# A change to a kernel

A Trainium2 kernel in raw Bass. Each change is traced through the code before it is run; then its result is given, and at the end why.

## The inputs

From the reference program:

~~~python
D_MODEL = 1024
BATCH = 1
SEQ = 256
DEPTH = 1
MIX = D_MODEL // 2
GM_CHUNK = 128
GM_GROUPS = 4
GM_GW = MIX // GM_GROUPS
CONV_WIDTH = 4
LRU_BLOCKS = 8
LRU_BW = MIX // LRU_BLOCKS
LRU_C = 8.0
N_HEADS = 8
HEAD_DIM = MIX // N_HEADS
N_KV = 2
HPG = N_HEADS // N_KV
CMP_LEN = 32
CMP_STRIDE = 16
SLC_LEN = 64
SLC_TOPN = 8
WIN = 512
Q_BLOCK = 128
NSA_Q = N_HEADS * HEAD_DIM
NSA_KV = N_KV * HEAD_DIM
POOL_WINDOWS = (2, 4, 8, 16)
POOL_GROUPS = len(POOL_WINDOWS)
POOL_GW = MIX // POOL_GROUPS
N_BRANCH = 4
N_GROUPS = 4
EXPERTS_PER_GROUP = 4
N_EXPERTS = N_GROUPS * EXPERTS_PER_GROUP
EXPERT_TOPK = 2
D_EXPERT = D_MODEL // 2
EPS = 1e-6
NEG_INF = -1e30
FORCE_SCORE = 1e6
IN_SPLITS = (MIX, MIX, MIX, MIX, NSA_Q, 6 * NSA_KV, 3 * N_HEADS, MIX, N_BRANCH * D_MODEL)
N_IN = sum(IN_SPLITS)
_gather_bg = jax.vmap(jax.vmap(_gather_blocks))
DEPTH_2 = 2
CHUNK = 64
HEAD_DIM_2 = 64
NORM_EPS = 1e-6
D_RWKV = D_MODEL // 2
N_RWKV_HEADS = D_RWKV // HEAD_DIM_2
D_CONV = D_MODEL // 2
def setup_inputs(seed=0):
    out = dict(first_inputs(seed))
    for name, value in second_inputs(seed + 1).items():
        if name != "x":
            out[name + "_2"] = value
    return out
def setup_inputs(seed=0):
    import zlib
    import numpy as np
    out = dict(_drawn_inputs(seed))
    spreads = {}
    factors = {'gm_norm_g': 8.0,
     'gm_b': 2.703,
     'lru_ba': 8.0,
     'lru_bx': 8.0,
     'cmp_pe': 8.0,
     'pool_scale': 2.914,
     'router_b_expert': 4.842,
     'a_lnx_g_2': 4.844,
     'a_lnx_b_2': 3.607,
     'b_ln_g_2': 3.477,
     'b_ln_b_2': 3.665,
     'c_q_norm_g_2': 7.591,
     'c_k_norm_g_2': 8.0,
     'router_b_group': 8.0}
    for name, (base, spread) in spreads.items():
        noise = np.random.default_rng([zlib.crc32(name.encode()), seed]).standard_normal(out[name].shape)
        drawn = base * np.exp(spread * noise) if base else spread * noise
        out[name] = jnp.asarray(drawn.astype(out[name].dtype))
    for name, factor in factors.items():
        out[name] = (out[name] * factor).astype(out[name].dtype)
    return out
~~~

## The kernel

This version passes the check below. Parts that the changes do not touch are left out, as marked.

~~~python
import numpy as np
import concourse.bass as bass
from concourse import mybir
from contextlib import ExitStack
FP32 = mybir.dt.float32
BF16 = mybir.dt.bfloat16
F32R = mybir.dt.float32r
ACT = mybir.ActivationFunctionType
ALU = mybir.AluOpType
AX = mybir.AxisListType
P = 128
D = 1024
T = 256
KD = D // P
# ... lines 15 to 17 left out
UNIT = 2048
UC = UNIT // KD
SPLIT = 3
RING = 5
# ... lines 22 to 38 left out
ARENA = 26368
SIDES_2 = ["gu", "kk", "kn", "bo"] + ["f"] + [f"hs{n}" for n in range(8)]
SCALE = HD ** -0.5
N_GRP = 4
GRP_STEPS = N_EXP // N_GRP * D_EXP // UC
MOE_PLACES = 3 * N_GRP * GRP_STEPS
N_TILES = N_GRP + 1
N_SLOT = N_TILES * P
HALF = N_TILES - 1
LAST_TILE = N_TILES - 2
# ... lines 49 to 51 left out
BESIDE = 3 * GRP_STEPS
# ... lines 53 to 56 left out
        if i is not None and (SIZE_OF[i], j) not in gate_at:
# ... lines 58 to 74 left out
    at, table = 0, {}
# ... lines 76 to 154 left out
    both = np.stack([g, u], 4).transpose(3, 0, 2, 1, 4, 5).reshape(-1, 2, P, UNIT)
# ... lines 156 to 163 left out
    both = np.stack([g, u], 4).transpose(3, 0, 2, 1, 4, 5).reshape(-1, 2, P, UNIT)
# ... lines 165 to 239 left out
def build(nc, x, gains, stream, small_1, cmp_w1, small_2, consts, slots, out):
    n_units = stream.shape[0]
    with ExitStack() as ctx:
# ... lines 243 to 245 left out
        def S(name):
            if name not in sems:
                sems[name] = ctx.enter_context(nc.semaphore("s_" + name))
            return sems[name]
        with nc.sbuf_tensor("ring_lo", [P, RING, UNIT], F32R) as ring_lo:
# ... lines 251 to 253 left out
        with nc.sbuf_tensor("late_1", [P, DEAD_1], F32R) as late_1:
            pass
        sm1 = sb("sm1", [P, W_1])
        sm2 = sb("sm2", [P, W_2])
        X = sb("X", [P, TT, D])
        with nc.sbuf_tensor("cmp_area", [P, 2 * 32 * HD], FP32) as cmp_area:
            pass
        with nc.sbuf_tensor("xg_2", [P, 2, KD, P], F32R) as xg_2:
            pass
        G = sb("G", [P, 2, D])
        with nc.sbuf_tensor("f_hi", [P, TT, D], F32R) as f_hi:
            pass
        H = sb("H", [P, KD, T])
        with nc.sbuf_tensor("f_lo", [P, TT, D], F32R) as f_lo:
            pass
# ... lines 269 to 272 left out
        xg_h = sb("xg_h", [P, KD, HD])
        hid_h = sb("hid_h", [P, 2, P])
        with nc.sbuf_tensor("arena", [P, ARENA], FP32) as arena:
            pass
        with nc.sbuf_tensor("arena_r", [P, ARENA], F32R) as arena_r:
            pass
        w_a = sb("w_a", [P, SPLIT, 2, UNIT], F32R)
        with nc.sbuf_tensor("xg", [P, 2, 2, KD, P], F32R) as xg:
            pass
        with nc.sbuf_tensor("h_route", [P, KD, T], FP32) as h_route:
            pass
        h_2 = sb("h_2", [P, 2, KD, T], F32R)
        w_b = sb("w_b", [P, SLOTS - SPLIT, 2, UNIT], F32R)
        with nc.sbuf_tensor("hid_m", [P, 2, 2, 2, P], F32R) as hid_m, nc.sbuf_tensor("place_m", [P, N_GRP, T], F32R) as place_m:
            pass
# ... lines 288 to 293 stand in the diff
        with nc.sbuf_tensor("ST", [P, TT, N_SLOT], F32R) as ST, nc.sbuf_tensor("sil_m", [P, UC], FP32) as sil_m, \
                nc.sbuf_tensor("mid_m", [P, 2, UC], FP32) as mid_m:
            pass
# ... lines 297 to 300 left out
        bank = [ctx.enter_context(nc.psum_tensor(f"bank{n}", [P, 512], FP32)) for n in range(8)]
        sums = bank[0:4]
        def C(name):
            a, w = OFF_C[name]
            return con[:, a:a + w]
# ... lines 306 to 365 left out
        g_max, k_max, rank, g_ofs, m1, m2, w1, w2, g_sum = (cut(2) for _ in range(9))
        g_exp, key, one_g, in_g, o1, o2, rest, tmp_8 = (tiles(cut(8), 2) for _ in range(8))
        count, size_at, first_at = (cut(4) for _ in range(3))
        larger = cut(16).rearrange("p (g h) -> p g h", g=4)
# ... lines 370 to 380 stand in the diff
        kkt, qt, kh, bh = (tiles(cut(MT * T), MT) for _ in range(4))
        bon, gup = (tiles(cut(MT * T), MT) for _ in range(2))
# ... lines 383 to 419 left out
        def small(at, width):
            return tiny[:, at:at + width]
# ... lines 422 to 439 left out
        FULL, unit = {}, 0
# ... lines 441 to 458 left out
        at = D_UNITS["moe"] + MOE_PLACES
# ... lines 460 to 468 left out
        GU0, SPLIT0, SLOT, PREV = {}, {}, {}, {}
# ... lines 470 to 510 left out
        for unit in (FULL["vs"][1] - 1, FULL["vw"][1] - 1):
# ... lines 512 to 515 left out
            s = SLOT[unit]
            return w_a[:, s, :, :] if s < SPLIT else w_b[:, s - SPLIT, :, :]
        def place_A(name, s):
# ... lines 519 to 535 stand in the diff
            return D_UNITS["moe"] + GATE_AT[SIZE_OF[i], j]
        def down_unit(s):
            i, j = SEQ[s]
            return D_UNITS["moe"] + DOWN_AT[SIZE_OF[i], j]
        def gated_at(s):
            i, j = SEQ[s]
            return ("m_pair", j + 1) if i == 0 else ("unit_used", used(gate_unit(s) + 1))
        def hidden_at(s):
            if SEQ[s][0] == HALF:
# ... lines 545 to 551 stand in the diff
        OUT_HI, OUT_LO = (("u0", "u1", "p0", "u2", "p1", "p2", "u3", "p3"), ("u0", "u1", "p0", "u2", "p1", "p2", "p3", "u3"))
        merged_hi, merged_lo = h_lo, f_lo[:, :, :].rearrange("p t (k n) -> p (t k) n", k=4)
        def merged_unit(n):
# ... lines 555 to 560 left out
        def blend_unit(n):
            unit = D_UNITS["ab_out"] + n
            return unit, (w_b[:, 0, 1, :], y_2[:, :, :].rearrange("p a n -> p (a n)"))[n]
# ... lines 564 to 623 left out
        AT = {}
# ... lines 625 to 631 left out
        def _(sp):
            group = {}
            def unit_at(u):
# ... lines 635 to 638 left out
                if size not in group:
                    sp.wait_ge(S("route_dve"), AT["by_size"])
# ... lines 641 to 650 left out
            sp.dma_start(X[:, 0, :], x[0:P, :]).then_inc(S("x"), 16)
            sp.dma_start(X[:, 1, :], x[P:T, :]).then_inc(S("x2"), 16)
# ... lines 653 to 665 left out
            for u in range(RING, n_units):
# ... lines 667 to 670 left out
                if u in gain_at:
                    name = gain_at[u]
                    if name == "ffn0":
                        sp.wait_ge(S("unit_used"), used(gate_unit(BESIDE + GRP_STEPS - 1) + 1))
# ... lines 675 to 681 left out
            for t in range(TT):
                for half in range(2):
                    d = slice(512 * half, 512 * half + 512)
                    sp.wait_ge(S("x_new"), new_rows("end", t, half))
                    sp.dma_start(out[t * P:(t + 1) * P, d], X[:, t, d]).then_inc(S("stored"), 16)
# ... lines 687 to 763 left out
        def _(act):
# ... lines 765 to 785 left out
            def split(name, n):
# ... lines 787 to 790 left out
                act.activation(w_slot(unit)[:, 0, :], ring[:, unit % RING, :], ACT.Copy).then_inc(S("w_hi"), 1)
# ... lines 792 to 816 left out
                    act.activation(h_route[:, 0:4, t * P:(t + 1) * P], tiles(bank[turn_bank("moe", t, 0)][:, :], 4), ACT.Copy)\
# ... lines 818 to 883 left out
            def turned_half(name, t, half):
                tok = slice(t * P, (t + 1) * P)
                ks, src = slice(4 * half, 4 * half + 4), tiles(bank[turn_bank(name, t, half)][:, :], 4)
                act.wait_ge(S("x_turned"), 4 * NB[name] + 2 * t + half + 1)
                if name == "ab":
                    act.activation(H[:, ks, tok], src, ACT.Copy).then_inc(S("h_32"), 1)
                else:
                    act.activation(h_hi[:, ks, tok], src, ACT.Copy).then_inc(S("h_hi"), 1)
# ... lines 892 to 954 left out
            def run_item(i):
# ... lines 956 to 977 left out
                if i == 5:
                    act.wait_ge(S("lam_dve"), AT["lam_abs"])
                    act.activation(lam_z, lam_t, ACT.Exp, scale=-1.0).then_inc(S("lam_act"), 1)
                    act.wait_ge(S("lam_dve"), AT["lam_u"])
                    act.activation(lam_l, lam_t, ACT.Ln).then_inc(S("lam_act"), 1)
                if i == 34:
                    act.wait_ge(S("lam_dve"), AT["log_a"])
                    act.activation(th_i[:, :, :], th_r[:, :, :], ACT.Tanh).then_inc(S("tanh_l"), 1)
                    act.activation(th_r[:, :, :], th_r[:, :, :], ACT.Exp).then_inc(S("decay"), 1)
                if i == 38:
                    act.wait_ge(S("lam_dve"), AT["e_ok"])
# ... lines 989 to 1007 left out
            post_moe()
            def sparse():
# ... lines 1010 to 1019 stand in the diff
                    act.activation(xg_h[:, :, :], tiles(bank[6][:, :], KD), ACT.Copy).then_inc(S("gat_hi"), 1)
                def y_high(i):
                    for half in range(2):
                        if i == 0:
                            act.wait_ge(S("m_pair"), GRP_STEPS + 1)
                        elif i == LAST_TILE and half == 0:
                            act.wait_ge(S("gathered"), LAST_HALF)
# ... lines 1027 to 1029 left out
                        act.activation(y_of(i)[:, 0, 512 * half:512 * half + 512], src[:, :], ACT.Copy).then_inc(S("y_hi"), 1)
                def y_half_high():
                    act.wait_ge(S("unit_used"), used(D_UNITS["moe"] + DOWN_AT[SIZE_OF[HALF], GRP_STEPS - 1]))
                    act.activation(y_of(HALF)[:, 0, :], bank[7][:, :], ACT.Copy).then_inc(S("y_hi"), 1)
                def silu(s):
                    i, j = SEQ[s]
                    wide = P if i == HALF else UC
                    if s == 0:
                        act.wait_ge(S("route_dve"), AT["rc_ok"])
                    act.wait_ge(S(gated_at(s)[0]), gated_at(s)[1])
                    act.activation(sil_m[:, 0:wide], bank[4][:, 0:wide], ACT.Silu, scale=rc[:, 6 * i + 4:6 * i + 5])\
                       .then_inc(S("m_silu"), 1)
                def hidden_high(s):
                    act.wait_ge(S("m_turned"), s + 1)
                    if SEQ[s][0] == HALF:
# ... lines 1045 to 1048 left out
                def places_out():
                    act.wait_ge(S("route_pe"), AT["placed"])
                    act.activation(place_m[:, 0:2, :], tiles(bank[2][:, :], 2), ACT.Copy)
                    act.activation(place_m[:, 2:4, :], tiles(bank[3][:, :], 2), ACT.Copy)
# ... lines 1053 to 1070 stand in the diff
                    if s == 23:
                        y_high(0)
                    if s == 24:
                        y_high(1)
                    if s == 25:
                        y_half_high()
                    if s == 33:
# ... lines 1078 to 1086 stand in the diff
                    silu(s)
                    if s == 1:
                        places_out()
                    for n in late:
                        split_at(n)
                hidden_high(SPARSE_STEPS - 1)
                y_high(LAST_TILE)
            def gated(name):
                last = STEPS[name] - 1
                def split_at(n):
                    at = in_order(name, n)
                    if at is not None:
                        split(*at)
                def silu(s, t):
# ... lines 1101 to 1106 left out
                    act.activation(sil[:, t, :], bank[4 + t][:, 0:UC], ACT.Silu, scale=rn[:, t:t + 1]).then_inc(S("silu"), 1)
                def hid_in(s, ts):
                    act.wait_ge(S("hid_turned"), TURN0[name] + s + ts.start + 1)
                    tok = slice(P * ts.start, P * ts.stop)
                    act.activation(hid_2[:, s % 2, :, 0, tok], tiles(bank[6][:, :], 2)[:, :, tok], ACT.Copy).then_inc(S("hid_hi"), 1)
                silu(0, 0)
                split(name, 3)
                split_at(4)
                silu(0, 1)
                split_at(5)
                for s in range(1, last):
                    silu(s, 0)
                    hid_in(s - 1, range(0, 2))
                    split_at(3 * s + 3)
# ... lines 1121 to 1156 left out
            act.activation(e_p[:, :, :], e_p[:, :, :], ACT.Exp).then_inc(S("exps"), 1)
            act.activation(e_n[:, :, :], cum_l[:, :, :], ACT.Exp, scale=-1.0).then_inc(S("exps"), 1)
# ... lines 1159 to 1171 left out
            act.activation(e_l[:, :, :], cum_l[:, :, :], ACT.Exp).then_inc(S("exps"), 1)
# ... lines 1173 to 1228 left out
            act.wait_ge(S("ln_dve"), AT["ln_centered"])
# ... lines 1230 to 1236 left out
            act.wait_ge(S("ln_dve"), AT["ln_scaled"])
# ... lines 1238 to 1258 left out
            for n in range(4):
# ... lines 1260 to 1265 left out
                if n == 2:
                    act.wait_ge(S("f_dve"), AT["f_abs"])
                    act.activation(fe[f_rows, :], fa[f_rows, :], ACT.Exp, scale=-1.0).then_inc(S("f_act"), 1)
                if n == 3:
                    act.wait_ge(S("f_dve"), AT["f_one"])
# ... lines 1271 to 1337 left out
        def _(dve):
# ... lines 1339 to 1343 left out
            def split(name, n):
                unit = split_unit(name, n)
                dve.wait_ge(S("w_hi"), SPLIT0[name] + n + 1)
                dve.tensor_tensor(w_slot(unit)[:, 1, :], ring[:, unit % RING, :], w_slot(unit)[:, 0, :].bitcast(FP32),
                                  ALU.subtract).then_inc(S("w_lo"), 1)
            def sum_half(name, t, half):
# ... lines 1350 to 1356 left out
                dve.tensor_tensor(F[:, t, d], sums[2 * t + half][:, :], G[:, 0, d], ALU.mult).then_inc(S("fg"), 1)
# ... lines 1358 to 1389 left out
            def turned_in(name, t):
                tok = slice(t * P, (t + 1) * P)
                for half in range(2):
                    ks, src = slice(4 * half, 4 * half + 4), tiles(bank[turn_bank(name, t, half)][:, :], 4)
                    dve.wait_ge(S("h_hi"), HI0[name] + 2 * t + half + 1)
                    dve.tensor_tensor(h_lo[:, ks, tok], src, h_hi[:, ks, tok].bitcast(FP32), ALU.subtract).then_inc(S("h_lo"), 1)
# ... lines 1396 to 1519 left out
            def lam_1():
                dve.wait_ge(S("lam_act"), AT["lam_z"])
                dve.tensor_scalar(lam_t, lam_z, 1.0, None, ALU.add).then_inc(S("lam_dve"), 1)
            def lam_2():
                dve.wait_ge(S("lam_act"), AT["lam_l"])
# ... lines 1525 to 1622 left out
                dve.tensor_copy(h_route[:, 4:8, t * P:(t + 1) * P], tiles(bank[turn_bank("moe", t, 1)][:, :], 4))\
# ... lines 1624 to 1632 left out
            def norm_moe():
                for t in range(TT):
                    dve.wait_ge(S(sums_ready("moe", t)[0]), sums_ready("moe", t)[1])
                    for half in range(2):
                        d = slice(512 * half, 512 * half + 512)
                        dve.tensor_tensor(X[:, t, d], sums[2 * t + half][:, :], X[:, t, d], ALU.add).then_inc(S("x_new"), 1)
# ... lines 1639 to 1644 left out
            def norm_experts():
                def rows_in(t):
                    for half, done in enumerate(("x_half", "x_moe")):
                        d = slice(512 * half, 512 * half + 512)
                        dve.wait_ge(S("scattered"), last_scattered(t, half))
                        dve.tensor_tensor(X[:, t, d], sums[2 * t + half][:, :], X[:, t, d], ALU.add).then_inc(S(done), 1)
                        dve.wait_ge(S("scattered"), last_scattered(TT - 1, half))
                        dve.wait_ge(S(done), t + 1)
                        dve.tensor_tensor(F[:, t, d], X[:, t, d], G[:, 1, d], ALU.mult).then_inc(S("hs"), 1)
# ... lines 1654 to 1711 left out
            def first_top(dst, src, top):
                link(dve.tensor_tensor(key, src, bc(top, 4), ALU.is_equal))
                link(dve.tensor_tensor(key, key, const_4("desc"), ALU.mult))
                link(dve.tensor_reduce(k_max, key, AX.X, ALU.max))
                return dve.tensor_tensor(dst, key, bc(k_max, 4), ALU.is_equal)
            def sparse():
# ... lines 1718 to 1725 stand in the diff
                    for half in range(2):
                        d = slice(512 * half, 512 * half + 512)
                        dve.wait_ge(S("y_hi"), Y_DONE[i] + half + 1)
                        src = bank[(half, 2 + half, 6 + half, 6 + half)[i]]
                        dve.tensor_tensor(y_of(i)[:, 1, d], src[:, :], y_of(i)[:, 0, d].bitcast(FP32), ALU.subtract)\
                           .then_inc(S("y_lo"), 1)
                def y_half_low():
# ... lines 1733 to 1743 stand in the diff
                    dve.wait_ge(S("m_silu"), s + 1)
                    dve.scalar_tensor_tensor(mid_m[:, s % 2, 0:wide], bank[4][:, wide:2 * wide], rc[:, e:e + 1], sil_m[:, 0:wide],
# ... lines 1746 to 1751 left out
                for t in range(TT):
                    dve.wait_ge(S("route_pe"), AT[f"lg_{t}"])
# ... lines 1754 to 1757 left out
                link(dve.tensor_reduce(g_max, gl, AX.X, ALU.max))
                first_top(one_g, gl, g_max).then_inc(S("route_dve"), 1)
                dve.tensor_tensor(g_exp, gl, bc(g_max, 4), ALU.subtract).then_inc(S("route_dve"), 1)
                dve.wait_ge(S("route_dve"), AT["one_g"])
# ... lines 1762 to 1765 left out
                for t in range(TT):
                    ins = dve.tensor_reduce(in_g[:, t, :], picked[:, t, :, :].rearrange("p g e -> p e g"), AX.X, ALU.add)
                link(ins)
                dve.wait_ge(S("route_pe"), AT["ranked"])
# ... lines 1770 to 1775 left out
                link(dve.tensor_reduce(size_at, larger, AX.X, ALU.add))
# ... lines 1777 to 1779 left out
                dve.tensor_copy(by_size[:, :], first_at).then_inc(S("route_dve"), 1)
                dve.wait_ge(S("route_dve"), AT["by_size"])
                link(dve.scalar_tensor_tensor(first_at, size_at, 1.0, size_at, ALU.is_ge, ALU.add))
                link(dve.tensor_tensor(tmp_8, one_g, first_at.unsqueeze(1).to_broadcast([P, 2, N_GRP]), ALU.mult))
                link(dve.tensor_reduce(g_ofs, tmp_8, AX.X, ALU.add))
                link(dve.tensor_scalar(g_ofs, g_ofs, float(P), None, ALU.mult))
                link(dve.tensor_tensor(tmp_8, tiles(bank[5][:, 0:8], 2), one_g, ALU.mult))
                link(dve.tensor_reduce(rank, tmp_8, AX.X, ALU.add))
                dve.wait_ge(S("slot_no"), 16)
                def place_tokens(t, a, z):
                    return dve.tensor_scalar(ST[:, t, a:z], slot_no[:, a:z], g_ofs[:, t:t + 1], rank[:, t:t + 1], ALU.subtract,
# ... lines 1791 to 1795 left out
                link(dve.tensor_reduce(m1, in_g, AX.X, ALU.max))
                link(first_top(o1, in_g, m1))
                link(dve.scalar_tensor_tensor(rest, o1, 2.0 * NEG, in_g, ALU.mult, ALU.add))
                link(dve.tensor_reduce(m2, rest, AX.X, ALU.max))
                dve.tensor_tensor(w2, m2, m1, ALU.subtract).then_inc(S("route_dve"), 1)
                link(first_top(o2, rest, m2))
                for n in range(4):
                    gather_lo(0, n)
                dve.wait_ge(S("route_act"), AT["rt_e"] + 1)
                link(dve.tensor_reduce(g_sum, g_exp, AX.X, ALU.add))
                link(dve.tensor_scalar(w1, w2, 1.0, None, ALU.add))
# ... lines 1807 to 1809 left out
                link(dve.tensor_tensor(w2, w2, w1, ALU.mult))
                link(dve.tensor_tensor(o1, o1, bc(w1, 4), ALU.mult))
                link(dve.tensor_tensor(o2, o2, bc(w2, 4), ALU.mult))
# ... lines 1813 to 1829 stand in the diff
                        y_low(1)
                    if s == 25:
                        y_half_low()
                    if s == 33:
# ... lines 1834 to 1849 stand in the diff
                hidden_low(SPARSE_STEPS - 1)
                split_at(len(MOE_SPLIT))
                y_low(LAST_TILE)
            def gated(name):
                last = STEPS[name] - 1
                def split_at(n):
                    at = in_order(name, n)
                    if at is not None:
                        split(*at)
# ... lines 1859 to 1862 left out
                def hid_left(s, ts):
                    n = TURN0[name] + s + ts.start + 1
                    dve.wait_ge(S("hid_hi"), n)
                    tok = slice(P * ts.start, P * ts.stop)
                    dve.tensor_tensor(hid_2[:, s % 2, :, 1, tok], tiles(bank[6][:, :], 2)[:, :, tok],
                                      hid_2[:, s % 2, :, 0, tok].bitcast(FP32), ALU.subtract).then_inc(S("hid_done"), 1)
                hid_made(0, 0)
                split(name, 3)
                split_at(4)
                hid_made(0, 1)
                split_at(5)
                for s in range(1, last):
                    hid_made(s, 0)
                    hid_left(s - 1, range(0, 2))
                    split_at(3 * s + 3)
                    hid_made(s, 1)
                    split_at(3 * s + 4)
                    split_at(3 * s + 5)
# ... lines 1881 to 2043 left out
            def spread(c):
# ... lines 2045 to 2057 left out
                dve.tensor_reduce(sums_c, ysq, AX.X, ALU.add).then_inc(S("gn_var"), 1)
# ... lines 2059 to 2064 left out
            def mixed(c):
                tok = slice(c * P, (c + 1) * P)
                dve.wait_ge(S("gn_out"), c + 1)
                link(dve.tensor_tensor(H[:, 0:MT, tok], H[:, 0:MT, tok], bon[:, :, tok], ALU.add))
                dve.tensor_tensor(H[:, 0:MT, tok], H[:, 0:MT, tok], gup[:, :, tok], ALU.mult).then_inc(S("y_rw"), 1)
            blend_low("u1")
            dve.wait_ge(S("ln_act"), AT["ln_mean"])
            dve.wait_ge(S("ln_dve"), AT["ln_conv"])
# ... lines 2073 to 2081 left out
            dve.wait_ge(S("ln_act"), AT["ln_root"])
            link(dve.reciprocal(rstd[:, :], rstd[:, :]))
            dve.wait_ge(S("ln_dve"), AT["ln_centered"])
# ... lines 2085 to 2117 left out
            def forget_2():
                dve.wait_ge(S("f_act"), AT["f_exp"])
                dve.tensor_scalar(fa[s, :], fe[s, :], 1.0, None, ALU.add).then_inc(S("f_dve"), 1)
            def forget_3():
                dve.wait_ge(S("f_dve"), AT["f_one"])
# ... lines 2123 to 2126 left out
            def forget_4():
                dve.wait_ge(S("f_dve"), AT["f_ratio"])
                dve.wait_ge(S("f_act"), AT["f_log"])
# ... lines 2130 to 2213 left out
        def _(pe):
# ... lines 2215 to 2238 left out
            def lo_ready(unit):
                pe.wait_ge(S(LO[unit][0]), LO[unit][1])
# ... lines 2241 to 2295 left out
            pe.wait_ge(S("w_hi"), 1)
# ... lines 2297 to 2459 left out
            def square(name, src, then, each):
                def part(t, n, ks=range(KD)):
                    tok, half = slice(t * P, (t + 1) * P), (n % 2) * UC
# ... lines 2463 to 2476 left out
            def w_out(t, n, ks):
                for k in ks:
# ... lines 2479 to 2483 left out
                    x_hi, x_lo = (x[:, k, t * P:(t + 1) * P] for x in (merged_hi, merged_lo))
                    ps = sums[2 * t + n][:, :]
                    pe.matmul(ps, x_hi, high, start=(k == 0), stop=False)
                    pe.matmul(ps, x_hi, low, start=False, stop=False)
                    ins = pe.matmul(ps, x_lo, high, start=False, stop=(k == KD - 1))
# ... lines 2489 to 2510 left out
            def sparse():
                keep_busy(5)
                pe.wait_ge(S("route_dve"), AT["one_g"])
                earlier, ones = C("gram")[:, 0:P], C("ones")
                pe.matmul(bank[5][:, 0:4], earlier, one_g[:, 0, :], start=True, stop=True)
                pe.matmul(bank[5][:, 4:8], earlier, one_g[:, 1, :], start=True, stop=False)
                pe.matmul(bank[5][:, 4:8], ones, one_g[:, 0, :], start=False, stop=True)
# ... lines 2518 to 2524 stand in the diff
                            if i == 0 and n == 0 and k == 0:
# ... lines 2526 to 2532 stand in the diff
                    pe.wait_ge(S("slots_ok"), 2 * TT)
                    for k in range(KD):
                        for t in range(TT):
                            for a, f in enumerate((f_hi, f_lo)):
                                ins = pe.matmul(bank[6][:, k * HD:(k + 1) * HD], f[:, t, k * P:(k + 1) * P],
                                                ST[:, t, N_GRP * P:N_GRP * P + HD], start=(t == 0 and a == 0),
                                                stop=(t == TT - 1 and a == 1))
                    ins.then_inc(S("gathered"), 1)
                def spread_weights(n):
                    if n == 0:
                        pe.wait_ge(S("route_dve"), AT["w_6"])
                    for t in range(TT):
                        ins = pe.matmul(bank[7][:, 6 * n:6 * n + 6], ST[:, t, n * P:(n + 1) * P].bitcast(FP32), w_6[:, t, :],
                                        start=(t == 0), stop=(t == TT - 1))
                    if n == N_TILES - 1:
                        ins.then_inc(S("route_pe"), 1)
                def gate_up(s, half):
# ... lines 2550 to 2561 stand in the diff
                    if i:
                        ins.then_inc(S("unit_used"), 1)
                    elif half == 1:
                        ins.then_inc(S("m_pair"), 1)
                def gate_up_half(s, half):
# ... lines 2567 to 2569 left out
                    for k in range(4):
                        for c in range(2):
                            ins = pe.matmul(bank[4][HD * c:HD * c + HD, 0:T], xg_h[:, 4 * half + k, :],
# ... lines 2573 to 2575 left out
                def down(s, fs=range(2)):
# ... lines 2577 to 2579 left out
                    lo_ready(down_unit(s))
# ... lines 2581 to 2583 left out
                    for n, (f, half) in enumerate(places):
                        x_hi, x_lo = (hid_m[:, s % 2, f, a, :] for a in range(2))
                        ps, d = bank[(half, 2 + half, 6 + half, 6 + half)[i]][:, :], slice(512 * half, 512 * half + 512)
                        pe.matmul(ps, x_hi, w[0][:, f, d], start=(j == 0 and f == 0), stop=False)
                        pe.matmul(ps, x_hi, w[1][:, f, d], start=False, stop=False)
                        ins = pe.matmul(ps, x_lo, w[0][:, f, d], start=False, stop=(j == GRP_STEPS - 1 and f == 1))
                        if s == SPARSE_STEPS - 1 and n == 1:
                            ins.then_inc(S("gathered"), 1)
                    if fs.stop == 2 and i:
                        ins.then_inc(S("unit_used"), 1)
                    elif j == GRP_STEPS - 1 and i == 0:
                        ins.then_inc(S("m_pair"), 1)
# ... lines 2596 to 2606 left out
                def turn(s):
                    pe.wait_ge(S("m_ok"), s + 1)
                    if s:
                        pe.wait_ge(S(hidden_at(s - 1)[0]), hidden_at(s - 1)[1])
                    for f in range(1 if SEQ[s][0] == HALF else 2):
                        ins = pe.transpose(bank[5][:, f * P:(f + 1) * P], mid_m[:, s % 2, f * P:(f + 1) * P], C("ident"))
# ... lines 2613 to 2638 stand in the diff
                                               ST[:, t, n * P:(n + 1) * P].bitcast(FP32), C("ident"))
                    ins.then_inc(S("route_pe"), 1)
                keep_busy(6)
                for n in range(4):
                    gather(0, n)
                gather_half()
                keep_busy(10, 4)
                for s, (i, j) in enumerate(SEQ):
# ... lines 2647 to 2653 stand in the diff
                    (gate_up_half if i == HALF else gate_up)(s, 1)
                    if s == 1:
                        turn_places()
                    if s == 2:
                        pe.wait_ge(S("route_act"), AT["place_ok"])
# ... lines 2659 to 2663 left out
                        turn(s)
                        down(s - 1, range(1, 2))
# ... lines 2666 to 2688 stand in the diff
                keep_busy(4, 5)
                scatter_last(1)
                x_turn("ffn0", 0)
            def gated(name, then):
                u0, g0, last = D_UNITS[name], GU0[name], STEPS[name] - 1
                turns = [TURN0[name]]
                def first_gate_up(t):
                    w = [parts(u0 + j, 4) for j in range(2)]
                    for j in range(2):
                        if t == 0:
                            lo_ready(u0 + j)
                        pe.wait_ge(S("h_hi"), HI0[name] + 2 * t + j + 1)
                        for k in range(4):
                            x_hi = h_hi[:, 4 * j + k, t * P:(t + 1) * P]
                            pe.matmul(bank[4 + t][:, :], x_hi, w[j][0][:, k, :], start=(j == 0 and k == 0), stop=False)
                            pe.matmul(bank[4 + t][:, :], x_hi, w[j][1][:, k, :], start=False, stop=False)
# ... lines 2705 to 2716 left out
                def gate_up(s, t):
                    pe.wait_ge(S("hid_ok"), 2 * (g0 + s - 1) + t + 1)
                    a = place_A(name, s)
                    for j in range(2):
# ... lines 2721 to 2723 left out
                        for k in range(4):
                            x_hi, x_lo = (x[:, 4 * j + k, t * P:(t + 1) * P] for x in (h_hi, h_lo))
# ... lines 2726 to 2743 left out
                def down(s, t, f, half):
                    w = parts(u0 + place_D(name, s), 2)
                    x_hi, x_lo = (hid_2[:, s % 2, f, a, t * P:(t + 1) * P] for a in range(2))
# ... lines 2747 to 2794 left out
            def ab_unit_tile(n, t, first=False):
                tok = slice(t * P, (t + 1) * P)
# ... lines 2797 to 2856 left out
            def rank_ones(c):
                tok = slice(c * P, (c + 1) * P)
# ... lines 2859 to 2870 left out
            for c in range(TT):
                tok = slice(c * P, (c + 1) * P)
# ... lines 2873 to 2963 left out
            for n in range(N_INV + 1):
# ... lines 2965 to 2980 left out
                if n == N_INV - 1:
                    mw_in(n)
                    solve(0)
                    pe.wait_ge(S("ln_dve"), AT["ln_conv"])
# ... lines 2985 to 2996 left out
            pe.wait_ge(S("ln_act"), AT["ln_sq"])
            ln_sums(T, ctmp)
            solve(1)
            pe.wait_ge(S("ln_act"), AT["ln_root"])
# ... lines 3001 to 3052 left out
            def c_part(i, t, half):
# ... lines 3054 to 3058 left out
                for k in range(4):
                    x_hi, x_lo = (x[:, 4 * half + k, t * P:(t + 1) * P] for x in (h_hi, h_lo))
# ... lines 3061 to 3068 left out
            def first_part(t):
                unit, ps = D_UNITS["c"], bank[c_bank(t)][:, :]
                w = [parts(unit + half, 4) for half in range(2)]
                for half in range(2):
                    lo_ready(unit + half)
                    pe.wait_ge(S("h_hi"), HI0["c"] + 2 * t + half + 1)
                    for k in range(4):
                        x_hi = h_hi[:, 4 * half + k, t * P:(t + 1) * P]
# ... lines 3077 to 3114 left out
            def gate_quarter(j):
                u, c, late = j // 4, j % 4 // 2, j % 2
# ... lines 3117 to 3162 left out
            def c_out(t, n, ks):
                if t == 0:
                    pe.wait_ge(S("f_lo"), TT + ks.stop)
                for k in ks:
# ... lines 3167 to 3170 left out
                    x_hi, x_lo = (x[:, k, t * P:(t + 1) * P] for x in (fo_hi, fo_lo))
# ... lines 3172 to 3224 left out
~~~

## The check

Each version is built for the chip and then run in the instruction-level simulator with its race detector on. The run must end, and the outputs must be finite and agree with the reference within bounds. A version can fail by a data race, a semaphore race, a deadlock, NaN or inf, wrong values, a read of memory that it has not written, or a refusal by the build. The simulator fills memory that was never written with NaN and refuses most reads of bytes that still belong to an earlier tile. The race detector takes semaphore waits and drains, with what follows from them, as order. Queue order serves between TensorE's matmuls and transposes, except in the row-tile case below; on another engine it does not order a compute instruction's write after an earlier compute instruction's read, whatever the distance. It also counts as data races, when nothing orders them, two engines on one PSUM bank and 32-partition quadrant, reads included; two matmuls from different row tiles of one tiling mode into one bank and quadrant; and two Pool instructions in which different Q7 cores both read or both write the same 16 partitions, the cores being counted from each operand's start partition. A wait on an engine's compute instruction covers its earlier compute instructions. Most reads of SBUF or PSUM bytes last written under another tensor's name are refused, padding included.

## Change 1, to the kernel above

~~~diff
--- before.py
+++ after.py
@@ -288,6 +288,8 @@
         hid_2 = sb("hid_2", [P, 2, 2, 2, T], F32R)
         with nc.sbuf_tensor("y_2", [P, 2, D], F32R) as y_2:
             pass
+        with nc.sbuf_tensor("xg_3", [P, 2, KD, P], F32R) as xg_3:
+            pass
         F = sb("F", [P, TT, D])
         with nc.sbuf_tensor("junk", [P, TT, 2 * D], BF16) as junk:
             pass
@@ -370,11 +372,11 @@
         picked = cut(32).rearrange("p (t g e) -> p t g e", t=2, g=4)
         w_6 = tiles(cut(12), 2)
         def tokens_of(i):
-            return (xg[:, 0, :, :, :], xg[:, 1, :, :, :], xg_2[:, :, :, :], xg[:, 1, :, :, :], xg_h)[i]
+            return (xg[:, 0, :, :, :], xg[:, 1, :, :, :], xg_2[:, :, :, :], xg_3[:, :, :, :])[i]
         def y_of(i):
             if i == HALF:
                 return late_1[:, 0:2 * 512].rearrange("p (a n) -> p a n", a=2)
-            return xg[:, 0, :, :, :].rearrange("p a k n -> p a (k n)") if i == 1 else y_2[:, :, :]
+            return xg[:, int(i in (0, LAST_TILE)), :, :, :].rearrange("p a k n -> p a (k n)")
         def place_of(i):
             return place_m[:, i, :] if i < N_GRP else late_1[:, 4 * MIX:4 * MIX + T]
         cut = Carve(arena, ARENA)
@@ -519,17 +521,18 @@
             return 3 * s - 1 if s else 0
         def place_D(name, s):
             return 3 * STEPS[name] - 1 if s == STEPS[name] - 1 else 3 * s + 4
-        GATHERED = {0: 0, HALF: 4, 2: 5, LAST_TILE: 9}
-        EVACUATED = {0: 0, 1: 4, HALF: 8, 2: 9, LAST_TILE: 13}
-        LOWERED = {0: 0, 1: 4, 2: 8, LAST_TILE: 12}
+        GATHERED = {0: 0, HALF: 4, 2: 5}
+        HALF_OUT, ALL_LOW = 9, 16
         Y_DONE = {0: 0, 1: 2, HALF: 4, 2: 5, LAST_TILE: 7}
-        LAST_HALF = 14
+        LAST_HALF = 10
+        def evacuated(i, n):
+            return (n + 1, 4 + n + 1, HALF_OUT + 2 * n + 1, HALF_OUT + 2 * n + 2)[i]
         def splits_of(s):
             if s >= BESIDE:
                 n = 3 * (s - BESIDE) + 27
                 return (n,), (n + 1, n + 2) if s < SPARSE_STEPS - 1 else (n + 1,)
             if s % 3 == 0:
-                return ((s + 2,), (s + 3,)) if s else ((), ())
+                return (s + 2,) if s else (), (s + 3,)
             return ((s + 3,) if s % 3 == 1 else (), (26,) if s == BESIDE - 1 else ())
         def gate_unit(s):
             i, j = SEQ[s]
@@ -545,7 +548,7 @@
                 return "m_hi", s + 1
             return "m_lo", sum(i != HALF for i, j in SEQ[:s + 1])
         def last_scattered(t, half):
-            return 4 + 2 * half + t + 1
+            return 2 * half + t + 1
         def out_unit(n):
             unit = D_UNITS["c_out"] + n
             return unit, w_a[:, 2 - 2 * (n // 2), n % 2, :], len(MG_ITEMS) + len(OUT_HI) + len(AB_PARTS) + n + 1
@@ -1010,10 +1013,10 @@
                 def split_at(n):
                     split(*(("moe", n) if n < len(MOE_SPLIT) else ("ffn0", n - len(MOE_SPLIT))))
                 def gather_hi(i, n):
-                    act.wait_ge(S("gathered"), GATHERED[0 if i == 1 else i] + n + 1)
-                    if i == 1:
-                        act.wait_ge(S("gat_lo"), n + 1)
-                    src = bank[6 if i == 2 else n][:, :].rearrange("p (k b c) -> p k b c", k=2, b=2)[:, :, int(i in (1, LAST_TILE)), :]
+                    act.wait_ge(S("gathered"), GATHERED[i - i % 2] + n + 1)
+                    if i % 2:
+                        act.wait_ge(S("gat_lo"), n + 1 if i == 1 else 8 + 2 * n + 1)
+                    src = bank[6 if i >= 2 else n][:, :].rearrange("p (k b c) -> p k b c", k=2, b=2)[:, :, int(i in (1, LAST_TILE)), :]
                     act.activation(tokens_of(i)[:, 0, 2 * n:2 * n + 2, :], src, ACT.Copy).then_inc(S("gat_hi"), 1)
                 def gather_half_out():
                     act.wait_ge(S("gathered"), GATHERED[HALF] + 1)
@@ -1053,18 +1056,18 @@
                     act.activation(place_of(HALF), bank[6][:, 0:T], ACT.Copy).then_inc(S("route_act"), 1)
                 act.wait_ge(S("route_dve"), AT["rt_1"])
                 act.activation(g_exp, g_exp, ACT.Exp).then_inc(S("route_act"), 1)
-                act.wait_ge(S("route_dve"), AT["rt_2"])
-                act.activation(w2, w2, ACT.Exp).then_inc(S("route_act"), 1)
-                act.activation(sil_m[:, 0:1], C("ones")[:, 0:1], ACT.Silu)
                 for n in range(4):
+                    if n == 2:
+                        act.wait_ge(S("route_dve"), AT["rt_2"])
+                        act.activation(w2, w2, ACT.Exp).then_inc(S("route_act"), 1)
                     gather_hi(0, n)
                 split_at(0)
                 for n in range(4):
                     gather_hi(1, n)
                 split_at(1)
                 gather_half_out()
+                act.activation(small(245, 1), C("ones")[:, 0:1], ACT.Silu)
                 split_at(2)
-                split_at(3)
                 for s, (i, j) in enumerate(SEQ):
                     if s:
                         hidden_high(s - 1)
@@ -1078,9 +1081,7 @@
                         y_high(2)
                     if 11 <= s < 15:
                         gather_hi(2, s - 11)
-                    if s in (29, 30):
-                        for n in (2 * s - 58, 2 * s - 57):
-                            gather_hi(LAST_TILE, n)
+                        gather_hi(LAST_TILE, s - 11)
                     early, late = splits_of(s)
                     for n in early:
                         split_at(n)
@@ -1718,8 +1719,8 @@
                 def split_at(n):
                     split(*(("moe", n) if n < len(MOE_SPLIT) else ("ffn0", n - len(MOE_SPLIT))))
                 def gather_lo(i, n):
-                    dve.wait_ge(S("gat_hi"), EVACUATED[i] + n + 1)
-                    src = bank[6 if i == 2 else n][:, :].rearrange("p (k b c) -> p k b c", k=2, b=2)[:, :, int(i in (1, LAST_TILE)), :]
+                    dve.wait_ge(S("gat_hi"), evacuated(i, n))
+                    src = bank[6 if i >= 2 else n][:, :].rearrange("p (k b c) -> p k b c", k=2, b=2)[:, :, int(i in (1, LAST_TILE)), :]
                     dve.tensor_tensor(tokens_of(i)[:, 1, 2 * n:2 * n + 2, :], src, tokens_of(i)[:, 0, 2 * n:2 * n + 2, :].bitcast(FP32),
                                       ALU.subtract).then_inc(S("gat_lo"), 1)
                 def y_low(i):
@@ -1733,11 +1734,6 @@
                     dve.wait_ge(S("y_hi"), Y_DONE[HALF] + 1)
                     dve.tensor_tensor(y_of(HALF)[:, 1, :], bank[7][:, :], y_of(HALF)[:, 0, :].bitcast(FP32), ALU.subtract)\
                        .then_inc(S("y_lo"), 1)
-                def add_back(q, t):
-                    dve.wait_ge(S("scattered"), 2 * q + t + 1)
-                    for half in range(2):
-                        d = slice(512 * half, 512 * half + 512)
-                        dve.tensor_tensor(X[:, t, d], sums[2 * t + half][:, :], X[:, t, d], ALU.add).then_inc(S("x_part"), 1)
                 def middle(s):
                     i, j = SEQ[s]
                     wide, e = P if i == HALF else UC, 6 * i + j // 2
@@ -1813,17 +1809,18 @@
                 dve.tensor_tensor(w_6[:, :, 0:4], o1, o2, ALU.add)
                 dve.tensor_copy(w_6[:, :, 4:6], bc(rn, 2)).then_inc(S("route_dve"), 1)
                 split_at(0)
+                split_at(1)
                 for n in range(4):
                     gather_lo(1, n)
-                split_at(1)
                 dve.wait_ge(S("route_pe"), AT["rc_full"])
                 dve.tensor_copy(rc, bank[7][:, 0:6 * N_TILES]).then_inc(S("route_dve"), 1)
                 dve.wait_ge(S("route_dve"), AT["rc_ok"])
                 split_at(2)
-                split_at(3)
                 for s, (i, j) in enumerate(SEQ):
                     if s and SEQ[s - 1][0] != HALF:
                         hidden_low(s - 1)
+                    if s > BESIDE:
+                        split_at(splits_of(s - 1)[1][1])
                     if s == 23:
                         y_low(0)
                     if s == 24:
@@ -1834,16 +1831,12 @@
                         y_low(2)
                     if 11 <= s < 15:
                         gather_lo(2, s - 11)
+                        gather_lo(LAST_TILE, s - 11)
                     middle(s)
-                    if s in (26, 27, 34, 35):
-                        add_back(s // 34, s % 2 if s < 34 else s % 34)
-                    if s in (29, 30):
-                        for n in (2 * s - 58, 2 * s - 57):
-                            gather_lo(LAST_TILE, n)
                     if s == SPARSE_STEPS - 1:
                         continue
                     early, late = splits_of(s)
-                    for n in early + late:
+                    for n in early + (late[0:1] if s >= BESIDE else late):
                         split_at(n)
                     if s == SPARSE_STEPS - 3:
                         both_gains()
@@ -2518,7 +2511,7 @@
                 pe.matmul(bank[5][:, 8:12], ones, one_g[:, 0, :], start=True, stop=False)
                 pe.matmul(bank[5][:, 8:12], ones, one_g[:, 1, :], start=False, stop=True).then_inc(S("route_pe"), 1)
                 def gather(i, n):
-                    at = 2 * P * (i // 2)
+                    at = P * i
                     for k in range(2):
                         d = slice((2 * n + k) * P, (2 * n + k + 1) * P)
                         for t in range(TT):
@@ -2526,7 +2519,7 @@
                                 pe.wait_ge(S("slots_ok"), t + 1)
                                 pe.wait_ge(S("f_lo"), t + 1)
                             for a, f in enumerate((f_hi, f_lo)):
-                                ins = pe.matmul(bank[6 if i == 2 else n][:, k * T:(k + 1) * T], f[:, t, d], ST[:, t, at:at + 2 * P],
+                                ins = pe.matmul(bank[6 if i else n][:, k * T:(k + 1) * T], f[:, t, d], ST[:, t, at:at + 2 * P],
                                                 start=(t == 0 and a == 0), stop=(t == TT - 1 and a == 1))
                     ins.then_inc(S("gathered"), 1)
                 def gather_half():
@@ -2550,12 +2543,25 @@
                     i, j = SEQ[s]
                     unit, x = gate_unit(s) + half, tokens_of(i)
                     w = parts(unit, 4)
+                    if s == 0:
+                        pe.wait_ge(S("w_hi"), SPLIT0["moe"] + half + 1)
+                        for k in range(4):
+                            x_hi, x_lo = (x[:, a, 4 * half + k, :] for a in range(2))
+                            pe.matmul(bank[4][:, :], x_hi, w[0][:, k, :], start=(half == 0 and k == 0), stop=False)
+                            pe.matmul(bank[4][:, :], x_lo, w[0][:, k, :], start=False, stop=False)
+                        if half == 1:
+                            for n in range(N_TILES):
+                                spread_weights(n)
+                        lo_ready(unit)
+                        for k in range(4):
+                            ins = pe.matmul(bank[4][:, :], x[:, 0, 4 * half + k, :], w[1][:, k, :], start=False,
+                                            stop=(half == 1 and k == 3))
+                        if half == 1:
+                            ins.then_inc(S("m_pair"), 1)
+                        return
                     lo_ready(unit)
                     for k in range(4):
                         x_hi, x_lo = (x[:, a, 4 * half + k, :] for a in range(2))
-                        if s == 0 and half == 1:
-                            for n in range(2 * k, min(2 * k + 2, N_TILES)):
-                                spread_weights(n)
                         pe.matmul(bank[4][:, :], x_hi, w[0][:, k, :], start=(half == 0 and k == 0), stop=False)
                         pe.matmul(bank[4][:, :], x_hi, w[1][:, k, :], start=False, stop=False)
                         ins = pe.matmul(bank[4][:, :], x_lo, w[0][:, k, :], start=False, stop=(half == 1 and k == 3))
@@ -2613,26 +2619,22 @@
                     ins.then_inc(S("m_turned"), 1)
                 def scatter(q):
                     pe.wait_ge(S("y_lo"), (5, 7)[q])
-                    if q:
-                        pe.wait_ge(S("x_part"), 4)
-                        pe.wait_ge(S("gat_lo"), LOWERED[LAST_TILE] + 4)
                     for t in range(TT):
                         tok = slice(t * P, (t + 1) * P)
                         for half in range(2):
                             for i in ((0, 1), (2,))[q]:
                                 for a in range(2):
                                     ins = pe.matmul(sums[2 * t + half][:, :], place_of(i)[:, tok],
-                                                    y_of(i)[:, a, 512 * half:512 * half + 512], start=(i != 1 and a == 0),
-                                                    stop=(q == 1 and a == 1))
+                                                    y_of(i)[:, a, 512 * half:512 * half + 512], start=(i == 0 and a == 0),
+                                                    stop=False)
                         if q == 0:
                             for a in range(2):
                                 for half in range(2):
                                     h = slice(HD * half, HD * half + HD)
-                                    ins = pe.matmul(sums[2 * t + half][:, :], place_of(HALF)[h, tok], y_of(HALF)[h, a, :],
-                                                    start=False, stop=(a == 1))
-                        ins.then_inc(S("scattered"), 1)
+                                    pe.matmul(sums[2 * t + half][:, :], place_of(HALF)[h, tok], y_of(HALF)[h, a, :],
+                                              start=False, stop=False)
                 def turn_places():
-                    pe.wait_ge(S("gat_hi"), EVACUATED[HALF] + 1)
+                    pe.wait_ge(S("gat_hi"), HALF_OUT)
                     for n in range(N_TILES):
                         for t in range(TT):
                             ins = pe.transpose(bank[(2, 2, 3, 3, 6)[n]][:, (n % 2) * T + t * P:(n % 2) * T + (t + 1) * P],
@@ -2647,7 +2649,7 @@
                     if s:
                         pe.wait_ge(S("m_ok"), s)
                     if j == 0:
-                        pe.wait_ge(*((S("gat_hi"), EVACUATED[HALF] + 1) if i == HALF else (S("gat_lo"), LOWERED[i] + 4)))
+                        pe.wait_ge(*((S("gat_hi"), HALF_OUT) if i == HALF else (S("gat_lo"), (4, 8, ALL_LOW, ALL_LOW)[i])))
                     (gate_up_half if i == HALF else gate_up)(s, 0)
                     if s and s < SPARSE_STEPS - 1:
                         turn(s - 1)
@@ -2666,23 +2668,17 @@
                     elif s:
                         (down_half if SEQ[s - 1][0] == HALF else down)(s - 1)
                     if 10 <= s < 14:
-                        pe.wait_ge(S("gat_lo"), LOWERED[2] + s - 10)
+                        pe.wait_ge(S("gat_lo"), 8 + 2 * (s - 10))
                         gather(2, s - 10)
                     if s in (25, 33):
                         scatter(s // 33)
-                    if s in (28, 29):
-                        pe.wait_ge(S("x_part"), 4)
-                        for n in (2 * s - 56, 2 * s - 55):
-                            gather(LAST_TILE, n)
                 def scatter_last(half):
                     i, d = LAST_TILE, slice(512 * half, 512 * half + 512)
                     pe.wait_ge(S("y_lo"), Y_DONE[i] + half + 1)
-                    if half == 0:
-                        pe.wait_ge(S("x_part"), 8)
                     for t in range(TT):
                         for a in range(2):
-                            ins = pe.matmul(sums[2 * t + half][:, :], place_of(i)[:, t * P:(t + 1) * P], y_2[:, a, d],
-                                            start=(a == 0), stop=(a == 1))
+                            ins = pe.matmul(sums[2 * t + half][:, :], place_of(i)[:, t * P:(t + 1) * P], y_of(i)[:, a, d],
+                                            start=False, stop=(a == 1))
                         ins.then_inc(S("scattered"), 1)
                 down(SPARSE_STEPS - 1)
                 scatter_last(0)
~~~

### Trace

1. The diff, hunk by hunk.
   - `xg_3` [P,2,KD,P] is declared at the address `F` takes, beside `y_2`.
   - `tokens_of` gives tile 3 `xg_3` and drops index 4. `y_of` puts tiles 0 and 3 in `xg[:,1]`, and tiles 1 and 2 in `xg[:,0]`.
   - The count tables, `LAST_HALF`, `evacuated`, `splits_of(0)` and `last_scattered` are renumbered.
   - ACT: `gather_hi` waits and bank change, the `w2` Exp moves, the Silu warm-up writes `small(245, 1)`, and tile 3 is evacuated at s = 11..14.
   - DVE: `gather_lo` matches, `add_back` is gone, split 1 precedes `gather_lo(1, n)`, and split `late[1]` moves one step later.
   - PE: `gather(2, n)` serves tiles 2 and 3 from bank 6, s = 0 `gate_up` is reordered, and the scatters accumulate in banks 0..3 to the end.

2. Sequence. `GRP_STEPS` is 8 and `BESIDE` is 24. Steps 0..23 interleave tiles 0, 1 and HALF, 24..31 are tile 2, and 32..39 are tile 3. This agrees with `y_high(0)` at 23 and `scatter(1)` at 33. HALF is 4 and LAST_TILE is 3.

3. `gathered`: tile 0 gives 1..4, `gather_half` 5, `gather(2, n)` 6..9, and the last `down` adds one at `n == 1`, so 10. `LAST_HALF = 10` agrees. `GATHERED[i - i % 2]` gives 0 for tiles 0 and 1, and 5 for tiles 2 and 3. Both tiles read one matmul group, since `at = P * i` = 256 and 256 columns cover slots 256..511, tiles 2 and 3.

4. `gat_hi`: tile 0 is 1..4, tile 1 is 5..8, half is 9 = `HALF_OUT`. Then tile 2 chunk n is 10+2n and tile 3 chunk n is 11+2n. `evacuated(2, n)` = 9+2n+1 and `evacuated(3, n)` = 9+2n+2 match. `gat_lo`: 1..4, 5..8, then 9+2n for tile 2 and 10+2n for tile 3, ending at 16 = `ALL_LOW`. ACT waits `8 + 2 * n + 1` before tile 3, so DVE's tile 2 read of bank 6 is finished. DVE's tile 3 read waits on ACT's. No ACT/DVE overlap in bank 6 remains within a chunk.

5. Can PE overwrite bank 6 too early? Step 10 waits for 8, and step 11 waits for 10, both lows of chunk 0. Step 13 waits for 14. The next chunk's evacuations follow its `gathered`. The earlier bank 6 user, `turn_places`, is read by ACT before `place_ok`, which PE awaits at s = 2. The later user is `down(24)` at step 25, behind the step 24 wait `gat_lo >= 16`.

6. Deadlock over those steps? At PE step 11 the wait for 10 comes after gate/up(11) and `turn(10)`. ACT step 11 needs `m_turned` for 10, then `gathered` 6. DVE step 11 needs `m_hi`, then `gat_hi`. Nothing there needs PE beyond the wait, so the loop of waits is open.

7. `xg_3` against `F` and `y_2`. Each `with ...: pass` frees its range, and `F` takes it at 2048 words, exactly `xg_3`'s size. The last readers of `F` before the experts feed `f_hi`, `f_lo` and the route. PE waits `f_lo` before `gather(0, 0)`, and ACT's first write to `xg_3` waits for `gathered >= 6`. The later `F` write in `norm_experts` waits on `scattered`, which PE raises after gate/up(39), the last `xg_3` read. All halves are written under the name `xg_3` before `tokens_of(3)` is read. `both_gains` at s = 37 is unseen; the old code kept `y_2` live there too, at the same address.

8. `y_of(0)` in `xg[:,1]`, which held tile 1's tokens. Their last reader is `gate_up(22, ·)`. `y_high(0)` waits `m_pair >= 9`: eight gate/up increments plus `down(21)`. That `down` is issued in step 22 after `gate_up(22, 1)`, and the Trainium skill states that matmuls start and complete in program order. The write is ordered after the reads.

9. `y_of(2)` overwrites `y_of(1)`, and `y_of(3)` overwrites `y_of(0)`. Both were read by `scatter(0)` in step 25. `y_high(3)` half 0 waits `gathered >= 10`, raised in `down(39)`. The tile 2 wait line is left out; its data comes from `down(31)` in step 32, later than `scatter(0)` on PE. `h_2` shares `xg`'s address: `turned_half` waits `x_turned`, and `x_turn("ffn0", 0)` stands after `scatter_last(1)`. DVE's `h_lo` waits on `h_hi`, so it follows as well.

10. Accumulation across scatters. `scatter(0)` starts each of banks 0..3 at `i == 0 and a == 0`, and the others use start False. Do other writes come into those banks between? Tile 2 and 3 downs use banks 6 and 7, and tile 3's gather no longer uses 0..3. The printed `keep_busy(4, 5)` names 5, apparently a bank. The skill's `has_written` rule makes later matmuls without `first_mm` add. `norm_experts` adds the sum to `X` once, and with `add_back` removed no part is counted twice.

11. Waits that left with `add_back`: `x_part` 4 and 8 guarded DVE reads of sums that no longer exist. `scattered` now comes only from `scatter_last`: half 0 gives 1, 2 and half 1 gives 3, 4, matching `2 * half + t + 1`. The 64-row HALF matmuls still put half 0 in bank 2t and half 1 in 2t+1, so different row tiles stay in different banks.

12. s = 0 `gate_up`. PE waits `w_hi` for hi parts and `lo_ready` before `w[1]`. Bank 4 starts once (half 0, k 0) and stops at half 1, k 3. Spread weights go to bank 7, each small group complete before the next start. `m_pair` is raised once, and the return avoids a second. Cycle test: DVE raises `w_6`, then splits 0 and 1, then tile 1 lows, then waits `rc_full`. ACT reaches split 1 after `gather_hi(1, 3)`, which needs only the tile 0 lows already done. PE gets `w_6`, then `lo_ready`. There is no cycle.

13. ACT's `w2` Exp sits after `gather_hi(0, 1)`. DVE raised rt_2 before its first `gather_lo`, so ACT passes, and DVE later waits `rt_e + 1`. The increment order on `route_act` is unchanged.

14. Splits. Split 3 now runs at the end of s = 0 and is first a gate unit for s = 3. On DVE: step 24 does 27, 28; step 25 does 29 after `hidden_low(24)`, then 30, 31; step 38 does 68, 69, 70; step 39 does 71; then 72. The order stays ascending, so `w_lo` counts hold. Down(25) in step 26 needs 31, done in DVE step 25. `hidden_low(24)` needs only `turn(24)` in PE step 25, whose gates 26, 27 are ready. Step 39 finds `splits_of(38)[1][1]` = 71, a valid index.

15. Does anyone call `tokens_of(4)`? `gate_up` is picked only for `i != HALF`, and the half path reads `xg_h` directly. Three lines of `gate_up_half` are left out. `small(245, 1)` lies in `tiny`, whose width and other users are left out; nothing printed reads or writes column 245. The two fp32 operands are legal for ACT.

16. Weighing. Every printed count, bank handover and alias closes. The riskiest new access is `y_high(0)` over tile 1's tokens in `xg[:,1]`, closed by `m_pair` at `GRP_STEPS + 1` on a later PE matmul. What remains is the unseen `tiny` column and possible stale names in omitted lines. The forecast is that the version will pass.

Verdict before the run: it passes the check (chance of passing: 83 in 100).

### Result

The version passed the check.

## Why change 1 passed

A near version failed with a data race:

~~~text
PsumBankConflict: PSUM bank conflict (core 0): Activation READ(bank0) and the earlier DVE READ(bank0) both use PSUM bank 0, partitions 0-31, and nothing orders them: the earlier instruction is DVE instruction #422 and engine Activation is only synchronized with DVE instructions through #417.
Prior Instruction I-4495 : DVE TensorTensor wait:S[s_gat_hi]>=1 out=[dt.float32r@xg_set+1024:[[4096, 128], [1, 256]]] in=[dt.float32@bank0_set:[[512, 128], [256, 2], [1, 128]], dt.float32@xg_set:[[4096, 128], [1, 256]]] op=AluOpType.subtract  update:S[s_gat_lo]++1
[cut]
~~~

From that version to this one:

~~~diff
--- before.py
+++ after.py
@@ -377,5 +377,5 @@
             if i == HALF:
                 return late_1[:, 0:2 * 512].rearrange("p (a n) -> p a n", a=2)
-            return xg[:, 0, :, :, :].rearrange("p a k n -> p a (k n)") if i == 1 else y_2[:, :, :]
+            return xg[:, int(i in (0, LAST_TILE)), :, :, :].rearrange("p a k n -> p a (k n)")
         def place_of(i):
             return place_m[:, i, :] if i < N_GRP else late_1[:, 4 * MIX:4 * MIX + T]
@@ -1015,4 +1015,6 @@
                 def gather_hi(i, n):
                     act.wait_ge(S("gathered"), GATHERED[i - i % 2] + n + 1)
+                    if i % 2:
+                        act.wait_ge(S("gat_lo"), n + 1 if i == 1 else 8 + 2 * n + 1)
                     src = bank[6 if i >= 2 else n][:, :].rearrange("p (k b c) -> p k b c", k=2, b=2)[:, :, int(i in (1, LAST_TILE)), :]
                     act.activation(tokens_of(i)[:, 0, 2 * n:2 * n + 2, :], src, ACT.Copy).then_inc(S("gat_hi"), 1)
@@ -1065,5 +1067,5 @@
                 split_at(1)
                 gather_half_out()
-                act.activation(sil_m[:, 0:1], C("ones")[:, 0:1], ACT.Silu)
+                act.activation(small(245, 1), C("ones")[:, 0:1], ACT.Silu)
                 split_at(2)
                 for s, (i, j) in enumerate(SEQ):
@@ -2676,5 +2678,5 @@
                     for t in range(TT):
                         for a in range(2):
-                            ins = pe.matmul(sums[2 * t + half][:, :], place_of(i)[:, t * P:(t + 1) * P], y_2[:, a, d],
+                            ins = pe.matmul(sums[2 * t + half][:, :], place_of(i)[:, t * P:(t + 1) * P], y_of(i)[:, a, d],
                                             start=False, stop=(a == 1))
                         ins.then_inc(S("scattered"), 1)
~~~

The weakest place is the handover of one PSUM bank between the two evacuating engines. `gather(0, n)` fills bank n with the tokens of tiles 0 and 1. ACT copies tile 0, DVE subtracts tile 0 from the same bank, and ACT then reads that bank again for tile 1. The line that keeps this right is `act.wait_ge(S("gat_lo"), n + 1 if i == 1 else 8 + 2 * n + 1)`.

Without it, `gather_hi(1, 0)` waits only for `gathered` >= 1, which the first gather already met. The near version's message names the DVE subtract on `bank0_set`, waiting `s_gat_hi` >= 1 and updating `s_gat_lo`. That is `gather_lo(0, 0)`, instruction #422, and ACT is synchronized with DVE only through #417. The ACT instruction is cut off; it is likely `gather_hi(1, 0)`.

The rule stands in the message and in the Trainium skill's PSUM page: two engines on one bank and quadrant conflict, reads against reads included.

The kernel before the change had the same guard under `if i == 1`. For tile 3 in bank 6, the same line waits for 9, 11, 13 and 15, the low part of tile 2's chunk. The other direction is closed by `dve.wait_ge(S("gat_hi"), evacuated(i, n))`.

On a chip. No chip run of this version is shown, and a pass in the simulator leaves that open.

The trace in hindsight. The forecast was right. Step 4 decided it for bank 6: 8+2n+1 before ACT's tile 3 read. For banks 0..3 the wait that the near version lacks is met only in passing, in step 12 ("which needs only the tile 0 lows already done"), as part of a deadlock check.

Step 16 therefore names `y_high(0)` as riskiest, where the near version shows the bank handover.

Step 15 is false in "Three lines of `gate_up_half` are left out": two markers of three lines each stand there, so six.

Step 10 guesses at `keep_busy` ("apparently a bank"). The order of `SEQ` in steps 2 and 8, `y_high(2)`'s wait in step 9, the `tiny` column in step 15 and `both_gains` in step 7 rest on left-out lines. The pass settles these for the simulator only.

Step 7 is also false in "the old code kept `y_2` live there too". In the old code `scatter(1)` in PE step 33 was the last reader of tile 2's data in `y_2`, and `y_high(LAST_TILE)` wrote it again only after the loop, so `y_2` held nothing needed at s = 37. `xg_3` does hold tile 3's tokens then, so the old code gives no assurance about `both_gains`.

To carry over. When ACT and DVE take turns reading one PSUM bank, check that the second tile's ACT read waits for DVE's read of the first, because two reads of one bank and quadrant also conflict.
